# A change to a kernel

A Trainium2 kernel in raw Bass. Each change is traced through the code before it is run; then its result is given, and at the end why.

## The inputs

From the reference program:

~~~python
D_MODEL = 1024
BATCH = 1
SEQ = 128
DEPTH = 2
DEC_BATCH = 1
DEC_SEQ = 256
PAST_LEN = 128
GRID_W = 64
Q_BLOCK = 128
HD = 64
A_HEADS = 6
A_KV = 2
A_WIDTH = A_HEADS * HD
B_HEADS = 6
B_DK = 32
B_WIDTH = B_HEADS * 2 * B_DK
C_WIDTH = 256
D_MIX = A_WIDTH + B_WIDTH + C_WIDTH
SPLITS = (A_HEADS * HD, A_KV * HD, A_KV * HD,
          B_HEADS * 2 * B_DK, B_HEADS * 2 * B_DK, B_WIDTH,
          C_WIDTH, C_WIDTH, C_WIDTH)
D_PROJ = 640 + 1152 + 768
ROPE_BASE = 10000.0
EPS = 1e-6
P_HEADS = 8
N_KEYS = 128
N_EXPERTS = N_KEYS * N_KEYS
P_QDIM = 256
P_HALF = P_QDIM // 2
P_TOPK = 16
P_CHUNK = 128
kernel_name = "hymba_diffusion_peer_step"
_drawn_inputs = setup_inputs
def setup_inputs(seed: int = 0) -> dict:
    key = jax.random.key(seed)
    ks = iter(jax.random.split(key, 40))
    nrm = lambda shape, scale=1.0: jax.random.normal(next(ks), shape, jnp.float32) * scale
    gain = lambda shape: 1.0 + 0.02 * jax.random.normal(next(ks), shape, jnp.float32)
    return {
        "x_prompt": nrm((BATCH, SEQ, D_MODEL)),
        "x_sample": nrm((DEC_BATCH, DEC_SEQ, D_MODEL)),
        "cache_a_k": nrm((DEC_BATCH, DEPTH, PAST_LEN, A_KV, HD)),
        "cache_a_v": nrm((DEC_BATCH, DEPTH, PAST_LEN, A_KV, HD)),
        "cache_b_k": nrm((DEC_BATCH, DEPTH, PAST_LEN, B_HEADS, 2, B_DK)),
        "cache_b_v": nrm((DEC_BATCH, DEPTH, PAST_LEN, B_HEADS, 2 * B_DK)),
        "c": nrm((DEC_BATCH, D_MODEL)),
        "c_ctx": nrm((D_MODEL,)),
        "ada_w": nrm((DEPTH, D_MODEL, 6 * D_MODEL), 0.5 * D_MODEL ** -0.5),
        "ada_b": nrm((DEPTH, 6 * D_MODEL), 0.02),
        "norm1_g": gain((DEPTH, D_MODEL)),
        "norm2_g": gain((DEPTH, D_MODEL)),
        "w_in": nrm((DEPTH, D_MODEL, D_PROJ), D_MODEL ** -0.5),
        "qn_a": gain((DEPTH, HD)),
        "kn_a": gain((DEPTH, HD)),
        "qn_b": gain((DEPTH, B_DK)),
        "kn_b": gain((DEPTH, B_DK)),
        "lam_q1": nrm((DEPTH, B_DK), 0.1),
        "lam_k1": nrm((DEPTH, B_DK), 0.1),
        "lam_q2": nrm((DEPTH, B_DK), 0.1),
        "lam_k2": nrm((DEPTH, B_DK), 0.1),
        "subln_g": gain((DEPTH, 2 * B_DK)),
        "out_norm_a": gain((DEPTH, A_WIDTH)),
        "out_norm_c": gain((DEPTH, C_WIDTH)),
        "conv_w": nrm((DEPTH, 3, C_WIDTH), 3 ** -0.5),
        "conv_b": nrm((DEPTH, C_WIDTH), 0.02),
        "w_out": nrm((DEPTH, D_MIX, D_MODEL), D_MIX ** -0.5),
        "peer_wq": nrm((DEPTH, D_MODEL, P_HEADS * P_QDIM), D_MODEL ** -0.5),
        "peer_keys": nrm((DEPTH, P_HEADS, 2, N_KEYS, P_HALF), P_HALF ** -0.5),
        "peer_u": nrm((DEPTH, N_EXPERTS, D_MODEL), D_MODEL ** -0.5),
        "peer_v": nrm((DEPTH, N_EXPERTS, D_MODEL), 1.0),
    }
def setup_inputs(seed=0):
    import zlib
    import numpy as np
    out = dict(_drawn_inputs(seed))
    spreads = {}
    factors = {'qn_a': 4.522,
     'kn_a': 2.785,
     'qn_b': 4.898,
     'lam_q1': 4.209,
     'lam_q2': 4.907,
     'lam_k2': 4.772,
     'subln_g': 3.103,
     'out_norm_a': 3.056,
     'out_norm_c': 3.379,
     'conv_b': 3.322,
     'cache_a_k': 8.0,
     'cache_a_v': 8.0}
    for name, (base, spread) in spreads.items():
        noise = np.random.default_rng([zlib.crc32(name.encode()), seed]).standard_normal(out[name].shape)
        drawn = base * np.exp(spread * noise) if base else spread * noise
        out[name] = __import__('jax').numpy.asarray(drawn.astype(out[name].dtype))
    for name, factor in factors.items():
        out[name] = (out[name] * factor).astype(out[name].dtype)
    return out
~~~

## The kernel

This version passes the check below. Parts that the changes do not touch are left out, as marked.

~~~python
from contextlib import ExitStack
import numpy as np
import concourse.bass as bass
from concourse import mybir
F32 = mybir.dt.float32
U32 = mybir.dt.uint32
ALU = mybir.AluOpType
ACT = mybir.ActivationFunctionType
AXX = mybir.AxisListType.X
P = 128
DM = 1024
KC = DM // P
DEPTH = 2
T = 3
COND = (1, 0, 0)
P_TILES, S_TILES = (0,), (1, 2)
EPS = 1e-6
HD, DK = 64, 32
A_HEADS, A_KV, B_HEADS, CW = 6, 2, 6, 256
AW, BW = A_HEADS * HD, B_HEADS * HD
# ... lines 21 to 28 left out
P_HEADS, TOPK = 8, 16
# ... lines 30 to 33 left out
NB = 512
ADA_CHUNKS = 6 * DM // NB
IN_CHUNKS = DPROJ // NB
OUT_CHUNKS = DM // NB
Q_CHUNKS = P_HEADS * 2 * P // NB
WRING = 2
RING_HOMES = 3
HOMES = WRING + RING_HOMES
HOME_ROWS = KC * NB // DM
UNIT_HEADS = P_HEADS // 2
UNIT = UNIT_HEADS * TOPK
UNITS_ALL = DEPTH * T * 2
RING = 14
LEAD = 14
LAG = 12
QUADS = 4
QROWS = P // QUADS
PER = P // UNIT
PARTS = 4
# ... lines 53 to 58 stand in the diff
HEADS = A_HEADS + B_HEADS
QK_PARTS = 4
# ... lines 61 to 64 left out
def steps(tiles):
    nt = len(tiles)
    kinds = ["norm"] * nt
    kinds += ["proj"] * (QK_CHUNKS * nt)
    kinds += (["late_proj"] + ["qk"] * QK_BESIDE) * ((IN_CHUNKS - QK_CHUNKS) * nt)
    kinds += ["keys_t"] * (1 if tiles == P_TILES else 3)
    kinds += (["tile"] + ["head"] * HEADS + ["last", "tile"]) * nt
    return kinds + ["out"] * (OUT_CHUNKS * nt) + ["norm"] * nt + ["qk"] + ["pq"] * 16
# ... lines 73 to 78 stand in the diff
PARAMS = {}
_at = 0
# ... lines 81 to 86 left out
C_ZERO, C_ID, C_IOTA, C_EPS, C_PLUS = 0, P, 3 * P, 3 * P + TOPK, 3 * P + TOPK + 1
C_PICK = C_PLUS + 3
N_CONST = C_PICK + ROWS
COND_AT, COND_COLS = 5, 5 + QROWS
# ... lines 91 to 94 left out
    def __init__(self, engine, sem, base=0, search_may=None):
        self.engine, self.sem, self.base, self.n = engine, sem, base, 0
        self.search_may = search_may
    def after(self, ins):
        self.n += 1
        ins.then_inc(self.sem, 1)
        self.engine.wait_ge(self.sem, self.base + self.n)
# ... lines 102 to 104 left out
class Piece:
    def __init__(self, stage, first=0, last=None, weight=None):
        kinds = steps(stage[1])
        weights = WEIGHTS[stage[1] == P_TILES]
        self.stage = stage
        self.weights = [weight or weights[kind] for kind in kinds[first:last]]
class Beside:
    def __init__(self, pieces, programs, items):
        self.steps = [(programs[piece.stage], weight) for piece in pieces for weight in piece.weights]
        self.share = sum(weight for _, weight in self.steps) / items
        self.due, self.done, self.at = 0.0, 0, 0
# ... lines 116 to 123 left out
            self.step()
    def end(self):
# ... lines 126 to 134 stand in the diff
        return (), 1
    if name == "start":
        return (Piece(P0, 0, split_at(P_TILES)),), 1
# ... lines 138 to 144 stand in the diff
        return (Piece(P1),), 3 * UNIT + 20
# ... lines 146 to 157 stand in the diff
    return order
REST_ITEMS = 40
S0_HALF = 23
S1_HALF = 20
def ada(l, first, last):
    return [("ada", l, n) for n in range(first, last)]
def modulation_plan():
# ... lines 165 to 181 stand in the diff
    order = list(FIRST)
    for l in range(DEPTH):
        for tiles in (P_TILES, S_TILES):
            nt, kinds = len(tiles), steps(tiles)
# ... lines 186 to 192 left out
            for _, _, made in sorted(found, key=lambda f: f[:2]):
                order += made
# ... lines 195 to 205 stand in the diff
    return found, latest
HOME, LATEST = homes()
ADA_ORDER = {which: n for n, which in enumerate(c for c in CHUNKS if c[0] == "ada")}
SAMPLES = [l * T + t for l in range(DEPTH) for t in S_TILES]
HOLD_BEFORE = {2 * tau: tau for tau in SAMPLES}
# ... lines 211 to 219 stand in the diff
    return order
LOOKUPS = lookups()
# ... lines 222 to 224 left out
        for at, _ in enumerate(dense_stages(*stage)):
# ... lines 226 to 229 left out
def start_beside(name, programs):
    some, items = pieces(name)
# ... lines 232 to 234 left out
def build(nc, x_prompt, x_sample, cache_a_k, cache_a_v, cache_b_k, cache_b_v, cond, ada_w, ada_b, norm_g,
          w_in, params, w_out, peer_wq, peer_keys, peer_u, peer_v, const, dense_const,
          y_prompt, y_sample, new_a_k, new_a_v, new_b_k, new_b_v):
    with ExitStack() as ctx:
        def sb(name, shape, dt=F32):
            return ctx.enter_context(nc.sbuf_tensor(name, shape, dt))
        def psum(name):
            return ctx.enter_context(nc.psum_tensor(name, [P, 2 * NB], F32))
        def sem(name):
            return ctx.enter_context(nc.semaphore(name))
        x = sb("x", [P, T, DM])
        consts = sb("consts", [P, N_CONST])
        ident = consts[:, C_ID:C_ID + P]
# ... lines 248 to 269 left out
            def __init__(self, tiles):
                n, first = len(tiles), tiles[0]
                self.slots = slots = 1 if n == 1 else 3
                self.at = first * P_HEADS * 2 * N_KEYS
                self.h_at = first * DM
                self.probs = self.take(5 * slots * P).rearrange("p (r n) -> p r n", r=5)
                self.probsT = self.take(2 * slots * P).rearrange("p (r n) -> p r n", r=2)
                self.conv_u = proj[:, 0:n, CI:CB]
                if n == 1:
                    kT = self.take(4 * P)
                    self.qT = self.take_h(6 * P)
                else:
                    self.past_va = self.take(P)
                    self.past_vb = self.take(BW)
                    self.qT = self.take(6 * P)
                    kT = self.take_h(4 * slots * P)
                    self.past_ka = self.take_h(P)
                    self.past_kb = self.take_h(BW)
                self.qT = self.qT.rearrange("p (c n) -> p c n", c=6)
                self.kT = kT.rearrange("p (c j n) -> p c j n", c=4, j=slots)
                assert self.at <= (first + n) * P_HEADS * 2 * N_KEYS and self.h_at <= (first + n) * DM
# ... lines 291 to 299 left out
        def home(c):
# ... lines 301 to 303 left out
            rows = ring[:, (h - WRING) * HOME_ROWS:(h - WRING + 1) * HOME_ROWS, :].rearrange("p r d -> p (r d)")
            return rows.rearrange("p (k n) -> p k n", k=KC)
        work_of = {P_TILES: Work(P_TILES), S_TILES: Work(S_TILES)}
        sumsq = sb("sumsq", [P, 4])
# ... lines 308 to 314 stand in the diff
        merge_ms = sb("merge_ms", [P, 8])
# ... lines 316 to 319 left out
        hit = sb("hit", [P, 2, TOPK, TOPK])
        cand = hit[:, 0]
# ... lines 322 to 336 stand in the diff
        coef = sb("coef", [P, PER, UNIT])
        turned = sb("turned", [P, P])
        turned_rows = sb("turned_rows", [P, UNIT])
        ps_acc = psum("ps_acc")
        ps_mb = psum("ps_mb")
        ps_mm = psum("ps_mm")
# ... lines 343 to 353 left out
        def scores_at(l, tiles, g, n):
            return mm(0, n) if tight(l, tiles) else mm(g, n)
        def probs_at(l, tiles, head, n):
# ... lines 357 to 362 stand in the diff
            return 1 if tight(l, tiles) else 2
        const_loaded = sem("const_loaded")
        x_loaded = sem("x_loaded")
        w_full = [sem(f"w_full{i}") for i in range(HOMES)]
# ... lines 367 to 394 left out
        score_mm = sem("score_mm")
        negmax_ready = sem("negmax_ready")
# ... lines 397 to 413 left out
        pq_ready = sem("pq_ready")
        ps_done = sem("ps_done")
        ps_ready = sem("ps_ready")
        picks_ready = sem("picks_ready")
# ... lines 418 to 425 left out
        tanh_ready = sem("tanh_ready")
# ... lines 427 to 432 stand in the diff
        acc_copied = sem("acc_copied")
# ... lines 434 to 442 left out
        def pcol(name):
            a, b = PARAMS[name]
            return par[:, a:b]
        def probs_slot(head, second=0):
# ... lines 447 to 451 left out
        def group_nth(l, tiles, i=0, per=1):
            return (l * 2 + (tiles == S_TILES)) * per + i + 1
# ... lines 454 to 544 left out
        def _(pool):
            pool.memset(mods[:].rearrange("p l d -> p (l d)"), 0.0).then_inc(mods_zero, 1)
            def base(tau):
                return float(tau // T * N_EXPERTS)
            def take_head(n):
                tau, h = n // P_HEADS, n % P_HEADS
                pool.wait_ge(picks_ready, n + 1)
                pool.sem_inc(gather_may, 1)
                pool.tensor_scalar(u_rows[:, n % 2, :], picks[:, n // UNIT_HEADS % 4, 0, n % UNIT_HEADS, :], base(tau), None, ALU.add).then_inc(picks_taken, 1)
# ... lines 554 to 562 stand in the diff
            def free_slot(place):
                home_of, row = divmod(place, HOME_ROWS)
                if home_of < RING_HOMES and row == 0:
                    pool.wait_ge(*used(LATEST[WRING + home_of]))
# ... lines 567 to 574 left out
            for place, (table, n) in enumerate(LOOKUPS):
                if table == "u":
                    if n % TOPK == 0:
                        take_head(n // TOPK)
                    src, rows = peer_u, u_rows[:, n // TOPK % 2, n % TOPK:n % TOPK + 1]
                else:
# ... lines 581 to 587 stand in the diff
        @block.tensor
        def _(pe):
# ... lines 590 to 624 left out
            def norm(l, tiles, stage):
                for j, t in enumerate(tiles):
# ... lines 627 to 632 left out
                    src = merged[:] if stage == 0 else h2[:, t, :]
# ... lines 634 to 637 left out
            def dense_stages(l, tiles):
                w_, nt = work_of[tiles], len(tiles)
                nk = w_.slots
                if l or tiles == S_TILES:
                    pe.wait_ge(ps_ready, group_nth(l, tiles, -1, 16))
                if l and tiles == S_TILES:
                    pe.wait_ge(u_used, l * 2 * T * UNIT)
                yield from norm(l, tiles, 0)
                pe.wait_ge(hT_ready, nth(l, tiles, 2, nt - 1))
                for n in range(IN_CHUNKS):
                    w = arrived("in", l, tiles, n)
# ... lines 649 to 674 left out
                for j, t in enumerate(tiles):
# ... lines 676 to 703 left out
                    def transpose_probs(head):
# ... lines 705 to 709 left out
                        if head >= buffers(l, tiles):
                            pe.wait_ge(pT_ready, nth(l, tiles, HEADS, j * HEADS + head - buffers(l, tiles)))
# ... lines 712 to 714 left out
                    def weigh_values(head):
# ... lines 716 to 721 stand in the diff
                                v = proj[:, s, VA + kv:VA + kv + HD] if s < nt else w_.past_va[:, kv:kv + HD]
# ... lines 723 to 731 left out
                    for head in range(HEADS):
# ... lines 733 to 736 left out
                        if head + 1 < HEADS and tight(l, tiles):
# ... lines 738 to 743 stand in the diff
                    weigh_values(HEADS - 1)
                    yield "last"
                    pe.wait_ge(merged_ready, nth(l, tiles, 1, j))
                    pe.wait_ge(pT_ready, nth(l, tiles, HEADS, (j + 1) * HEADS - 1))
                    for k in range(KC):
                        last = pe.transpose(transposed(l, tiles)[:, k * P:(k + 1) * P], merged[:, k * P:(k + 1) * P], ident)
                    last.then_inc(mergedT_mm, 1)
                    yield "tile"
                pe.wait_ge(mergedT_ready, nth(l, tiles, 1, nt - 1))
                for n in range(OUT_CHUNKS):
                    w = arrived("out", l, tiles, n)
                    for j, t in enumerate(tiles):
                        i = n * nt + j
                        if i >= 2:
                            pe.wait_ge(x_mixed, nth(l, tiles, OUT_CHUNKS, i - 2))
                        for k in range(KC):
                            pe.matmul(mm(i), hT[:, k, j * P:(j + 1) * P], w[:, k, :], start=(k == 0), stop=(k == KC - 1))
                        broadcast(ps_mb[:, (i % 2) * NB:(i % 2 + 1) * NB], l, t, GATE1, n0=n, n=1).then_inc(out_mm, 1)
                        yield "out"
                pe.wait_ge(x_mixed, nth(l, tiles, OUT_CHUNKS, OUT_CHUNKS * nt - 1))
                yield from norm(l, tiles, 1)
                pe.wait_ge(hT_ready, nth(l, tiles, 2, 2 * nt - 1))
                pe.wait_ge(keys_ready, group_nth(l, tiles))
                yield "qk"
                def half_scores(i):
# ... lines 769 to 774 stand in the diff
                    last.then_inc(ps_done, 1)
                for i in range(16):
                    if i % 4 == 0:
                        w = arrived("q", l, tiles, i // 4)
                    if i >= 2:
                        pe.wait_ge(pq_ready, group_nth(l, tiles, i - 2, 16))
                    for k in range(KC):
                        last = pe.matmul(mm(i, nt * P), w[:, k, (i % 4) * P:(i % 4 + 1) * P], hT[:, k, 0:nt * P],
                                         start=(k == 0), stop=(k == KC - 1))
# ... lines 784 to 792 stand in the diff
                pe.wait_ge(mod_added, DEPTH * ADA_CHUNKS)
                pe.wait_ge(coef_ready, unit + 1)
                if half:
# ... lines 796 to 805 stand in the diff
                for k in range(QUADS):
                    pe.wait_ge(row_full[slot("v", n + k)], landed("v", n + k))
                r = i // QUADS
                for b in range(2):
                    for k in range(QUADS):
                        at = (k * PART // QUADS + r % (PART // QUADS) + 1) * QROWS - PER - PER * r
                        last = pe.matmul(ps_acc[QROWS * k:QROWS * (k + 1), b * NB:(b + 1) * NB],
                                         coef_cols[:, i // PART % 2, at:at + QROWS], ring[:, slot("v", n + k), b * NB:(b + 1) * NB],
                                         start=(r == 0), stop=(r == UNIT // QUADS - 1), tile_position=(0, QROWS * k))
                last.then_inc(v_used, QUADS)
# ... lines 816 to 823 left out
            for g in segments():
# ... lines 825 to 840 stand in the diff
        @block.scalar
        def _(act):
            step = Steps(act, act_step)
            act.wait_ge(const_loaded, 3 * 16)
            act.activation(cond_work[:, 1], cond_work[:, 0], ACT.Exp, scale=-1.0).then_inc(cond_exp, 1)
# ... lines 846 to 857 left out
            def dense_stages(l, tiles):
# ... lines 859 to 898 left out
                for j in range(nt):
                    act.wait_ge(qT_mm, nth(l, tiles, 1, j))
                    act.activation(w_.qT, transposed(l, tiles)[:, 0:6 * P].rearrange("p (c n) -> p c n", c=6), ACT.Copy).then_inc(qT_ready, 1)
                    def exps(head):
                        for second, u in enumerate(units(head)):
                            g = j * UNITS + u
                            act.wait_ge(negmax_ready, nth(l, tiles, UNITS, g))
                            if not second and head >= 3:
                                act.wait_ge(pT_mm, nth(l, tiles, HEADS, j * HEADS + head - 3))
# ... lines 908 to 914 stand in the diff
                        if head >= 2:
                            act.wait_ge(pv_done, nth(l, tiles, HEADS, j * HEADS + head - 2))
                        act.activation(w_.probsT[:, head % 2, 0:nk * P], probs_at(l, tiles, head, nk * P), ACT.Copy).then_inc(pT_ready, 1)
                    exps(0)
                    yield "tile"
                    for head in range(HEADS):
                        if head:
# ... lines 922 to 927 stand in the diff
                    act.wait_ge(merge_meansq, nth(l, tiles, 1, j))
                    act.activation(merge_root[:], merge_ms[:], ACT.Sqrt).then_inc(merge_rooted, 1)
                    act.wait_ge(mergedT_mm, nth(l, tiles, 1, j))
                    act.activation(hT[:, :, j * P:(j + 1) * P], transposed(l, tiles)[:].rearrange("p (k n) -> p k n", k=KC),
                                   ACT.Copy).then_inc(mergedT_ready, 1)
# ... lines 933 to 949 left out
                def copy_scores(i):
# ... lines 951 to 953 left out
                    act.activation(to, key_scores_at(l, tiles, i, nt * P).rearrange("p (t n) -> p t n", t=nt), ACT.Copy).then_inc(ps_ready, 1)
                for i in range(16):
                    act.wait_ge(pq_mm, group_nth(l, tiles, i, 16))
                    if i >= 4:
                        act.wait_ge(ps_done, group_nth(l, tiles, i - 4, 16))
# ... lines 959 to 964 stand in the diff
            def gate_exps(unit):
                act.wait_ge(gate_diff, unit + 1)
                act.activation(gates_of(unit), poly[:], ACT.Exp).then_inc(gate_exp, 1)
# ... lines 968 to 981 stand in the diff
                if part == 0:
                    act.wait_ge(turned_ready, unit + 1)
                if n >= 2:
                    act.wait_ge(v_used, (n - 1) * PART)
                else:
                    act.wait_ge(cols_zero, 1)
                for j in range(PER):
                    rows = slice(j * UNIT, (j + 1) * UNIT)
                    at = QROWS - PER + j
                    cols = coef_cols[rows, n % 2, at:at + PART * QROWS]
                    cols = cols.rearrange("p (g r z) -> p g r z", g=QUADS, z=QROWS)[:, :, :, 0]
                    src = turned[rows, :].rearrange("p (g r z) -> p g r z", g=QUADS, z=PER)
                    src = src[:, :, part * PART // QUADS:(part + 1) * PART // QUADS, j]
                    last = act.activation(cols, src, ACT.Copy)
                last.then_inc(cols_ready, 1)
# ... lines 997 to 1009 left out
            for g in segments():
# ... lines 1011 to 1033 stand in the diff
                    if held_next is not None:
                        hold_rows(held_next)
        @block.vector
        def _(dve):
# ... lines 1038 to 1078 left out
            def dense_stages(l, tiles):
                w_, nt = work_of[tiles], len(tiles)
                nk = w_.slots
                neg_lam = lam_work[:, 5:6]
                yield from norm(l, tiles, 0)
# ... lines 1084 to 1089 stand in the diff
                                                        ALU.mult, ALU.add, lam_work[:, 1:2]))
                    dve.sem_inc(lam_sums, 1)
                def queries_and_keys():
# ... lines 1093 to 1105 left out
                    for j, t in enumerate(tiles):
# ... lines 1107 to 1112 left out
                        for v, gain in ((va[:, 0:A_HEADS], "qn_a"), (va[:, A_HEADS:], "kn_a"),
                                        (vb[:, 0:2 * B_HEADS], "qn_b"), (vb[:, 2 * B_HEADS:], "kn_b")):
                            last = dve.tensor_tensor(v, v, rowwise(v, pcol(gain)), ALU.mult)
# ... lines 1116 to 1119 left out
                        else:
                            table = dense[:, (t - 1) * ROPE_W:t * ROPE_W]
                            for v, cos, sin, d in ((va, table[:, 0:HD], table[:, HD:2 * HD], HD),
# ... lines 1123 to 1125 left out
                                for axis in range(2):
                                    for half in range(2):
                                        at, other = (2 * axis + half) * q, (2 * axis + 1 - half) * q
                                        last = dve.tensor_tensor(turned[:, :, at:at + q], v[:, :, other:other + q],
# ... lines 1130 to 1152 left out
                for j in range(nk):
                    yield "keys_t"
                for j, t in enumerate(tiles):
# ... lines 1156 to 1173 stand in the diff
                        dve.wait_ge(mergedT_mm, nth(l, tiles, 1, j - 1))
                    yc = merged[:, AW + BW:]
# ... lines 1176 to 1196 left out
                    dve.wait_ge(pv_done, nth(l, tiles, HEADS, (j + 1) * HEADS - 1))
                    ya = merged[:, 0:AW]
                    ya_heads = ya.rearrange("p (h d) -> p h d", d=HD)
                    yb = merged[:, AW:AW + BW]
# ... lines 1201 to 1207 stand in the diff
                    step.after(dve.tensor_tensor(squares, yb, yb, ALU.mult))
                    step.after(dve.tensor_reduce(merge_ms[:, 2:8], squares.rearrange("p (h d) -> p h d", d=HD), AXX, ALU.add))
# ... lines 1210 to 1237 left out
            def route(n):
# ... lines 1239 to 1245 left out
                for lo, src in ((0, scores), (8, st_rest)):
# ... lines 1247 to 1253 left out
                    if lo == 0:
                        for c in range(2):
                            half = src[:, c * N_KEYS:(c + 1) * N_KEYS]
# ... lines 1257 to 1263 stand in the diff
                flat = cand.rearrange("p a b -> p (a b)")
                step.before_search(dve.max(top[:, 0:8], flat))
# ... lines 1266 to 1269 left out
                step.after(dve.max_index(pair_pos[:, 8:16], top[:, 8:16], st_rest))
# ... lines 1271 to 1283 stand in the diff
                                         op0=ALU.mult, op1=ALU.add).then_inc(picks_ready, 1)
# ... lines 1285 to 1333 left out
            for g in segments():
# ... lines 1335 to 1341 stand in the diff
                        while routed < g.u * UNIT_HEADS + AHEAD:
# ... lines 1343 to 1363 left out
                if g.last:
                    side.end()
                    if g.beside == "p1":
                        for _ in range(P_HEADS):
# ... lines 1368 to 1374 stand in the diff
    parts = []
    for dim in (HD, DK):
# ... lines 1377 to 1439 left out
~~~

## The check

Each version is built for the chip and then run in the instruction-level simulator with its race detector on. The run must end, and the outputs must be finite and agree with the reference within bounds. A version can fail by a data race, a semaphore race, a deadlock, NaN or inf, wrong values, a read of memory that it has not written, or a refusal by the build. The simulator fills memory that was never written with NaN and refuses most reads of bytes that still belong to an earlier tile. The race detector takes semaphore waits and drains, with what follows from them, as order. Queue order serves between TensorE's matmuls and transposes, except in the row-tile case below; on another engine it does not order a compute instruction's write after an earlier compute instruction's read, whatever the distance. It also counts as data races, when nothing orders them, two engines on one PSUM bank and 32-partition quadrant, reads included; two matmuls from different row tiles of one tiling mode into one bank and quadrant; and two Pool instructions in which different Q7 cores both read or both write the same 16 partitions, the cores being counted from each operand's start partition. A wait on an engine's compute instruction covers its earlier compute instructions. Most reads of SBUF or PSUM bytes last written under another tensor's name are refused, padding included.

## Change 1, to the kernel above

~~~diff
--- before.py
+++ after.py
@@ -53,6 +53,10 @@
 PART = UNIT // PARTS
 SPREAD = PART * QROWS + QROWS
 GATE_AT = UNIT - 12
+EARLY_ROWS = (1, 5, 7, 11)
+ROWS_AT = UNIT - 8
+ROWS_HEAD = 2
+ROWS_PQ = 9
 AHEAD = 2
 ROWS = 12
 UNITS = A_HEADS + 2 * B_HEADS
@@ -73,6 +77,10 @@
 FIRST_PQ = 2 * AHEAD + 1
 def split_at(tiles):
     return len(steps(tiles)) - 16 + FIRST_PQ
+def after_out(tiles):
+    return steps(tiles).index("out") + OUT_CHUNKS * len(tiles)
+SPARSE = 2 * QUADS
+EARLY, LATE = (0, UNIT // 2), (UNIT // 2, UNIT)
 GELU_A = 0.044715
 GELU_B = float(np.sqrt(2.0 / np.pi))
 NEG = -3.0e38
@@ -126,9 +134,20 @@
         while self.at < len(self.steps):
             self.step()
 class Segment:
-    def __init__(self, u, v, beside=None, last=False):
+    def __init__(self, u, v, beside=None, last=False, rows=(0, UNIT)):
         self.u, self.v, self.beside, self.last = u, v, beside, last
+        self.first_row, self.end_row = rows
+        self.items = UNIT if u is not None else self.end_row - self.first_row
+        self.begins = v is not None and self.first_row == 0
+        self.ends = v is not None and self.end_row == UNIT
+        self.lag = LAG if u is not None and self.begins else 0
         self.next_u = None
+    def rows_added(self, i):
+        if self.v is None:
+            return None
+        if self.u is not None and self.first_row:
+            return self.first_row + i // SPARSE * QUADS if i % SPARSE == SPARSE - 1 else None
+        return self.first_row + i - self.lag - QUADS + 1 if i % QUADS == QUADS - 1 and i >= self.lag else None
 P0, S0, P1, S1 = (0, P_TILES), (0, S_TILES), (1, P_TILES), (1, S_TILES)
 def pieces(name):
     if name is None:
@@ -138,7 +157,9 @@
     if name == "s0_first":
         return (Piece(P0, split_at(P_TILES), None, 2.5), Piece(S0, 0, S0_HALF)), UNIT
     if name == "s0_last":
-        return (Piece(S0, S0_HALF, split_at(S_TILES)),), UNIT
+        return (Piece(S0, S0_HALF, after_out(S_TILES)),), UNIT
+    if name == "s0_end":
+        return (Piece(S0, after_out(S_TILES), split_at(S_TILES)),), UNIT // 2
     if name == "s0_rest":
         return (Piece(S0, split_at(S_TILES)),), REST_ITEMS
     if name == "p1":
@@ -146,12 +167,16 @@
     if name == "s1_first":
         return (Piece(S1, 0, S1_HALF),), UNIT
     if name == "s1_last":
-        return (Piece(S1, S1_HALF, split_at(S_TILES)),), UNIT
+        return (Piece(S1, S1_HALF, after_out(S_TILES)),), UNIT
+    if name == "s1_end":
+        return (Piece(S1, after_out(S_TILES), split_at(S_TILES)),), UNIT // 2
     return (Piece(S1, split_at(S_TILES)),), REST_ITEMS
 def segments():
-    order = (Segment(0, None, "s0_first", True), Segment(1, 0, "s0_last", True), Segment(2, 1, "s0_rest", True),
+    order = (Segment(0, None, "s0_first", True), Segment(1, 0, "s0_last", True),
+             Segment(None, 1, "s0_end", True, EARLY), Segment(2, 1, "s0_rest", True, LATE),
             Segment(3, 2, "p1"), Segment(4, 3, "p1"), Segment(5, 4, "p1"), Segment(None, 5, "p1", True),
-            Segment(6, None, "s1_first", True), Segment(7, 6, "s1_last", True), Segment(8, 7, "s1_rest", True),
+            Segment(6, None, "s1_first", True), Segment(7, 6, "s1_last", True),
+             Segment(None, 7, "s1_end", True, EARLY), Segment(8, 7, "s1_rest", True, LATE),
             Segment(9, 8), Segment(10, 9), Segment(11, 10), Segment(None, 11))
     for g, after in zip(order, order[1:]):
         g.next_u = after.u
@@ -165,17 +190,18 @@
     rest = ada(0, 4, ADA_CHUNKS) + ada(1, 0, ADA_CHUNKS)
     kinds = steps(P_TILES)
     heads = kinds.index("head")
-    out = kinds.index("out")
-    pq = kinds.index("pq")
-    places = [kinds.index("keys_t") - 1] * 2 + list(range(heads, heads + HEADS)) + [kinds.index("last")] * 2
-    places += [out + 1, out + 2, pq + 7, pq + 11]
-    prompt = {}
-    for at, which in zip(places, rest, strict=True):
+    places = [kinds.index("keys_t") - 1] * 2 + list(range(heads, heads + 10)) + [kinds.index("last")]
+    prompt, sample = {}, {}
+    for at, which in zip(places, rest):
         prompt.setdefault(at, []).append(which)
         if which == ("ada", 0, 9):
             prompt[at].append(("gain", 1))
-    prompt[places[-1]].append(("gain", 2))
-    return {P0: prompt}
+    keys_t = steps(S_TILES).index("keys_t")
+    places = [keys_t - 3] + [keys_t - 2] * 2 + [keys_t - 1] * 2 + [keys_t, keys_t + 1]
+    for at, which in zip(places, rest[13:], strict=True):
+        sample.setdefault(at, []).append(which)
+    sample[places[-1]].append(("gain", 2))
+    return {P0: prompt, S0: sample}
 FIRST = ada(0, 0, 4) + [("gain", 0)]
 PLAN = modulation_plan()
 def chunks():
@@ -195,11 +221,12 @@
     return order
 CHUNKS = chunks()
 CHUNK = {which: c for c, which in enumerate(CHUNKS)}
-FIRST_Q = CHUNK["q", 0, P_TILES, 0]
+FIRST_OUT, FIRST_Q = CHUNK["out", 0, P_TILES, 0], CHUNK["q", 0, P_TILES, 0]
 def homes():
     latest, times, found = [None] * HOMES, [0] * HOMES, []
     for c in range(len(CHUNKS)):
-        h = min(range(HOMES if c < FIRST_Q else WRING), key=lambda i: -1 if latest[i] is None else latest[i])
+        some = range(WRING) if c >= FIRST_Q else range(WRING, HOMES) if c >= FIRST_OUT else range(HOMES)
+        h = min(some, key=lambda i: -1 if latest[i] is None else latest[i])
         times[h] += 1
         found.append((h, times[h], latest[h]))
         latest[h] = c
@@ -211,9 +238,19 @@
 def lookups():
     order = []
     for g in segments():
-        lead = 0 if g.u is None or g.v is None else LEAD
+        if g.u is not None and g.v is not None and g.first_row:
+            for i in range(UNIT):
+                order.append(("u", g.u * UNIT + i))
+                r = g.rows_added(i)
+                if r is not None:
+                    order += [("v", g.v * UNIT + r + k) for k in range(QUADS)]
+            continue
+        if g.u is None:
+            order += [("v", g.v * UNIT + r) for r in range(g.first_row, g.end_row)]
+            continue
+        lead = 0 if g.v is None else LEAD
         for i in range(UNIT + lead):
-            if g.u is not None and i < UNIT:
+            if i < UNIT:
                 order.append(("u", g.u * UNIT + i))
             if g.v is not None and i >= lead:
                 order.append(("v", g.v * UNIT + i - lead))
@@ -308,7 +345,6 @@
         rstd = sb("rstd", [P, 4])
         qk_ms = sb("qk_ms", [P, 2, GA + GB])
         qk_root = sb("qk_root", [P, 2, GA + GB])
-        rowmax = sb("rowmax", [P, UNITS])
         negmax = sb("negmax", [P, UNITS])
         rowsum = sb("rowsum", [P, UNITS])
         rinv = sb("rinv", [P, UNITS])
@@ -322,15 +358,13 @@
         st_rest = hit[:, 1].rearrange("p a b -> p (a b)")
         half_top = sb("half_top", [P, 2, TOPK])
         half_idx = sb("half_idx", [P, 2, TOPK], U32)
-        half_idx_f = sb("half_idx_f", [P, 2, TOPK])
         pair_top = sb("pair_top", [P, 2, P_HEADS, TOPK])
         pair_pos = sb("pair_pos", [P, TOPK], U32)
         pair_ab = sb("pair_ab", [P, 2, TOPK], U32)
-        pair_ab_f = sb("pair_ab_f", [P, 2, TOPK])
         pair_key = sb("pair_key", [P, 2, TOPK])
         picks = sb("picks", [P, 4, PER, UNIT_HEADS, TOPK])
         u_rows = sb("u_rows", [P, 2, TOPK], U32)
-        v_rows = sb("v_rows", [P, UNIT], U32)
+        v_rows = sb("v_rows", [P, 2, UNIT], U32)
         gate_sum = sb("gate_sum", [P, UNIT_HEADS])
         dots = sb("dots", [P, 2, UNIT])
         poly = sb("poly", [P, UNIT])
@@ -357,6 +391,13 @@
             return mm(1, n) if tight(l, tiles) else tr(head, n)
         def key_scores_at(l, tiles, i, n):
             return tr(i, n) if (l, tiles) == P0 else ps_mb[:, (i % 2) * NB:(i % 2) * NB + n]
+        def rows_at(unit):
+            if unit not in EARLY_ROWS:
+                return ps_acc[:, P:2 * P]
+            return ps_mm[:, 0:P] if unit == UNITS_ALL - 1 else ps_mb[:, NB:NB + P]
+        def early_row(l, tiles):
+            unit = l * 2 * T + 1
+            return unit if tiles == S_TILES and unit in EARLY_ROWS else None
         def conv_up(l, tiles):
             return ps_mb[:, CW:2 * CW] if tight(l, tiles) else ps_mb[:, NB:NB + CW]
         def buffers(l, tiles):
@@ -427,6 +468,8 @@
         coef_ready = sem("coef_ready")
         turned_mm = sem("turned_mm")
         turned_ready = sem("turned_ready")
+        rows_mm = sem("rows_mm")
+        rows_ready = sem("rows_ready")
         rows_taken = sem("rows_taken")
         cols_zero = sem("cols_zero")
         cols_ready = sem("cols_ready")
@@ -554,9 +597,9 @@
                 pool.wait_ge(picks_taken, n + 1)
                 pool.sem_inc(gather_may, 1)
             def take_unit(unit):
-                pool.wait_ge(turned_ready, unit + 1)
+                pool.wait_ge(rows_ready, unit + 1)
                 pool.sem_inc(gather_may, 1)
-                pool.tensor_scalar(v_rows[:], turned_rows[:], base(unit // 2), None, ALU.add).then_inc(rows_taken, 1)
+                pool.tensor_scalar(v_rows[:, unit % 2, :], turned_rows[:], base(unit // 2), None, ALU.add).then_inc(rows_taken, 1)
                 pool.wait_ge(rows_taken, unit + 1)
                 pool.sem_inc(gather_may, 1)
             known = {"u": 0, "v": 0}
@@ -581,7 +624,7 @@
                     if n % UNIT == 0:
                         take_unit(n // UNIT)
                     i = pair_of(n % UNIT)
-                    src, rows = peer_v, v_rows[:, i:i + 1]
+                    src, rows = peer_v, v_rows[:, n // UNIT % 2, i:i + 1]
                 free_slot(place)
                 pool.indirect_dma_start(ring[:, place % RING, :], None, src,
                                         bass.IndirectOffsetOnAxis(ap=rows, axis=0)).then_inc(row_full[place % RING], 16)
@@ -716,6 +759,8 @@
                         pe.wait_ge(pT_ready, nth(l, tiles, HEADS, j * HEADS + head))
                         if head == 0:
                             pe.wait_ge(conv_read, nth(l, tiles, 1, j))
+                        if head == A_HEADS and j == nt - 1 and early_row(l, tiles) is not None:
+                            pe.wait_ge(rows_ready, early_row(l, tiles) + 1)
                         for s in range(nk):
                             if head < A_HEADS:
                                 col, kv = head * HD, (head // 3) * HD
@@ -738,6 +783,8 @@
                             scores(head + 1)
                         if head >= 2:
                             weigh_values(head - 2)
+                        if early_row(l, tiles) is not None and j == nt - 1 and head == ROWS_HEAD:
+                            turn_rows(early_row(l, tiles))
                         yield "head"
                     transpose_probs(HEADS - 1)
                     weigh_values(HEADS - 2)
@@ -769,6 +816,8 @@
                     pe.wait_ge(pq_ready, group_nth(l, tiles, i, 16))
                     if i >= 2:
                         pe.wait_ge(ps_ready, group_nth(l, tiles, i - 2, 16))
+                    if (l, tiles) == P1 and i == ROWS_PQ:
+                        pe.wait_ge(rows_ready, 2 * T)
                     for j in range(nt):
                         last = pe.matmul(key_scores_at(l, tiles, i, nt * P)[:, j * P:(j + 1) * P], pqT[:, i % 4, j * P:(j + 1) * P], keysT[:, i, :],
                                          start=True, stop=True)
@@ -784,9 +833,16 @@
                     last.then_inc(pq_mm, 1)
                     if i:
                         half_scores(i - 1)
+                    if (l, tiles) == P1 and i == ROWS_PQ:
+                        pe.wait_ge(ps_ready, group_nth(l, tiles, i - 2, 16))
+                        turn_rows(2 * T - 1)
                     if i == 15:
                         half_scores(15)
                     yield "pq"
+            def turn_rows(unit):
+                pe.wait_ge(picks_ready, (unit + 1) * UNIT_HEADS)
+                chosen = picks[:, unit % 4].rearrange("p z h k -> p (z h k)")
+                pe.transpose(rows_at(unit), chosen, ident).then_inc(rows_mm, 1)
             def turn(unit):
                 tau, half = unit // 2, unit % 2
                 made["turned"] += 1
@@ -796,10 +852,12 @@
                     pe.wait_ge(acc_copied, tau + 1)
                 elif tau:
                     pe.wait_ge(x_fed, tau)
-                chosen = picks[:, unit % 4].rearrange("p z h k -> p (z h k)")
-                pe.transpose(ps_acc[:, 0:P], coef[:].rearrange("p z k -> p (z k)"), ident)
-                pe.transpose(ps_acc[:, P:2 * P], chosen, ident).then_inc(turned_mm, 1)
+                pe.transpose(ps_acc[:, 0:P], coef[:].rearrange("p z k -> p (z k)"), ident).then_inc(turned_mm, 1)
+                if unit not in EARLY_ROWS:
+                    turn_rows(unit)
             def add_rows(unit, i):
+                if i == 0:
+                    pe.wait_ge(rows_ready, unit + 1)
                 if i % PART == 0:
                     pe.wait_ge(cols_ready, unit * PARTS + i // PART + 1)
                 n = unit * UNIT + i
@@ -825,16 +883,19 @@
                 if g.beside != of:
                     of = g.beside
                     side = start_beside(of, programs)
-                lag = 0 if g.u is None else LAG
-                if g.v is not None:
+                if g.begins:
                     turn(g.v)
-                for i in range(UNIT):
+                for i in range(g.items):
                     side.item()
-                    if g.v is not None and i % QUADS == QUADS - 1 and i >= lag:
-                        add_rows(g.v, i - lag - QUADS + 1)
-                for i in range(UNIT - lag if g.v is not None else UNIT, UNIT, QUADS):
-                    add_rows(g.v, i)
-                if g.v is not None and g.v % 2:
+                    if g.u == UNITS_ALL - 1 and i == ROWS_AT:
+                        pe.wait_ge(pq_ready, group_nth(*S1, 15, 16))
+                        turn_rows(g.u)
+                    r = g.rows_added(i)
+                    if r is not None:
+                        add_rows(g.v, r)
+                for r in range(UNIT - g.lag if g.begins else UNIT, UNIT, QUADS):
+                    add_rows(g.v, r)
+                if g.ends and g.v % 2:
                     gate_sum_rows(g.v // 2)
                 if g.last:
                     side.end()
@@ -908,7 +969,6 @@
                             if second and head - 2 >= A_HEADS:
                                 act.wait_ge(mix_ready, nth(l, tiles, B_HEADS, j * B_HEADS + head - 2 - A_HEADS))
                             act.activation(w_.probs[:, probs_slot(head, second), 0:nk * P], scores_at(l, tiles, g, nk * P), ACT.Exp, bias=negmax[:, u:u + 1],
-                                           scale=float(HD if u < A_HEADS else DK) ** -0.5,
                                            accum_out=rowsum[:, u:u + 1]).then_inc(exp_ready, 1)
                     def copy_probsT(head):
                         act.wait_ge(pT_mm, nth(l, tiles, HEADS, j * HEADS + head))
@@ -922,6 +982,8 @@
                             copy_probsT(head - 1)
                         if head + 1 < HEADS:
                             exps(head + 1)
+                        if early_row(l, tiles) is not None and j == nt - 1 and head == ROWS_HEAD:
+                            copy_rows(early_row(l, tiles))
                         yield "head"
                     copy_probsT(HEADS - 1)
                     yield "last"
@@ -959,6 +1021,8 @@
                     act.activation(pqT[:, i % 4, 0:nt * P], mm(i, nt * P), ACT.Copy).then_inc(pq_ready, 1)
                     if i:
                         copy_scores(i - 1)
+                    if (l, tiles) == P1 and i == ROWS_PQ:
+                        copy_rows(2 * T - 1)
                     if i == 15:
                         copy_scores(i)
                     yield "pq"
@@ -968,14 +1032,20 @@
             def gelu_tanh(unit):
                 act.wait_ge(poly_ready, unit + 1)
                 act.activation(poly[:], poly[:], ACT.Tanh, scale=GELU_B).then_inc(tanh_ready, 1)
+            def copy_rows(unit):
+                act.wait_ge(rows_mm, unit + 1)
+                if unit:
+                    act.wait_ge(rows_taken, unit)
+                for j in range(PER):
+                    rows = slice(j * UNIT, (j + 1) * UNIT)
+                    last = act.activation(turned_rows[rows, :], rows_at(unit)[rows, j:P:PER], ACT.Copy)
+                last.then_inc(rows_ready, 1)
             def copy_turned(unit):
+                if unit not in EARLY_ROWS:
+                    copy_rows(unit)
                 act.wait_ge(turned_mm, unit + 1)
                 if unit:
                     act.wait_ge(cols_ready, unit * PARTS)
-                    act.wait_ge(rows_taken, unit)
-                for j in range(PER):
-                    rows = slice(j * UNIT, (j + 1) * UNIT)
-                    act.activation(turned_rows[rows, :], ps_acc[rows, P + j:2 * P:PER], ACT.Copy)
                 act.activation(turned[:], ps_acc[:, 0:P], ACT.Copy).then_inc(turned_ready, 1)
             def spread(unit, part):
                 n = unit * PARTS + part
@@ -1011,23 +1081,26 @@
                 if g.beside != of:
                     of = g.beside
                     side = start_beside(of, programs)
-                lag = 0 if g.u is None else LAG
-                if g.v is not None:
+                if g.begins:
                     copy_turned(g.v)
                     spread(g.v, 0)
                     spread(g.v, 1)
-                for i in range(UNIT):
+                elif g.v is not None:
+                    spread(g.v, PARTS - 1)
+                for i in range(g.items):
                     side.item()
                     if g.u is not None and i == GATE_AT:
                         gate_exps(g.u)
-                    if g.v is not None and i in (PART + 1 + lag, 2 * PART + 1 + lag):
-                        spread(g.v, (i - lag) // PART + 1)
+                    if g.u == UNITS_ALL - 1 and i == ROWS_AT:
+                        copy_rows(g.u)
+                    if g.begins and i in (PART + 1 + g.lag, 2 * PART + 1 + g.lag):
+                        spread(g.v, (i - g.lag) // PART + 1)
                 if g.u is not None:
                     gelu_tanh(g.u)
                 held_next = HOLD_BEFORE.get(g.next_u)
                 if held_next is not None and not g.last:
                     hold_rows(held_next)
-                if g.v is not None and g.v % 2 == 0:
+                if g.ends and g.v % 2 == 0:
                     copy_sum(g.v)
                 if g.last:
                     side.end()
@@ -1084,6 +1157,8 @@
                 if tiles == P_TILES:
                     dve.wait_ge(params_loaded, (l + 1) * 32)
                     dve.tensor_copy(layer_base[:, l:l + 1], pcol("depth")[:, 2:3])
+                    dve.tensor_scalar(pcol("qn_a"), pcol("qn_a"), float(HD) ** -0.5, None, ALU.mult)
+                    step.after(dve.tensor_scalar(pcol("qn_b"), pcol("qn_b"), float(DK) ** -0.5, None, ALU.mult))
                     dve.tensor_tensor_reduce(scratch[:, 0:DK], pcol("lam_q1"), pcol("lam_k1"), 1.0, 0.0, ALU.mult, ALU.add,
                                              lam_work[:, 0:1])
                     step.after(dve.tensor_tensor_reduce(scratch[:, DK:2 * DK], pcol("lam_q2"), pcol("lam_k2"), 1.0, 0.0,
@@ -1156,18 +1231,16 @@
                     def maxima(head):
                         for u in units(head):
                             dve.wait_ge(score_mm, nth(l, tiles, UNITS, j * UNITS + u))
-                            step.after(dve.tensor_reduce(rowmax[:, u:u + 1], scores_at(l, tiles, j * UNITS + u, nk * P), AXX, ALU.max))
-                            dve.tensor_scalar(negmax[:, u:u + 1], rowmax[:, u:u + 1],
-                                              -float(HD if u < A_HEADS else DK) ** -0.5, None,
-                                              ALU.mult).then_inc(negmax_ready, 1)
+                            dve.tensor_reduce(negmax[:, u:u + 1], scores_at(l, tiles, j * UNITS + u, nk * P), AXX, ALU.max,
+                                              negate=True).then_inc(negmax_ready, 1)
                     def mix(head):
                         u = units(head)[0]
                         g = j * UNITS + u
                         dve.wait_ge(exp_ready, nth(l, tiles, UNITS, g + 1))
                         step.after(dve.reciprocal(rinv[:, u:u + 2], rowsum[:, u:u + 2]))
-                        dve.tensor_tensor(rinv[:, u + 1:u + 2], rinv[:, u + 1:u + 2], neg_lam, ALU.mult)
                         first = w_.probs[:, probs_slot(head), 0:nk * P]
-                        step.after(dve.tensor_scalar(first, first, rinv[:, u:u + 1], None, ALU.mult))
+                        step.after(dve.tensor_scalar(rinv[:, u + 1:u + 2], rinv[:, u + 1:u + 2], rowsum[:, u:u + 1], neg_lam,
+                                                     ALU.mult, ALU.mult))
                         dve.scalar_tensor_tensor(out=first, in0=w_.probs[:, probs_slot(head, 1), 0:nk * P], scalar=rinv[:, u + 1:u + 2],
                                                  in1=first, op0=ALU.mult, op1=ALU.add).then_inc(mix_ready, 1)
                     if j:
@@ -1201,7 +1274,8 @@
                     yb_heads = yb.rearrange("p (h d) -> p h d", d=HD)
                     dve.tensor_tensor(ya_heads, ps_mb[:, 0:AW].rearrange("p (h d) -> p h d", d=HD),
                                       rinv[:, 0:A_HEADS].unsqueeze(2).broadcast_to(ya_heads.shape), ALU.mult)
-                    step.after(dve.tensor_copy(yb, ps_mb[:, NB:NB + BW]))
+                    step.after(dve.tensor_tensor(yb_heads, ps_mb[:, NB:NB + BW].rearrange("p (h d) -> p h d", d=HD),
+                                                 rinv[:, A_HEADS:UNITS:2].unsqueeze(2).broadcast_to(yb_heads.shape), ALU.mult))
                     dve.tensor_tensor_reduce(scratch[:, 0:AW], ya, ya, 1.0, 0.0, ALU.mult, ALU.add, merge_ms[:, 0:1])
                     dve.tensor_tensor_reduce(scratch[:, AW:AW + CW], yc, yc, 1.0, 0.0, ALU.mult, ALU.add, merge_ms[:, 1:2])
                     squares = scratch[:, AW + CW:AW + CW + BW]
@@ -1257,7 +1331,6 @@
                             last = dve.match_replace(st_rest[:, c * N_KEYS:(c + 1) * N_KEYS], half_top[:, c, 0:8], half, NEG)
                     step.before_search(last)
                     yield
-                dve.tensor_copy(half_idx_f[:], half_idx[:])
                 step.before_search(dve.tensor_tensor(cand, half_top[:, 0].unsqueeze(2).broadcast_to(cand.shape),
                                                      half_top[:, 1].unsqueeze(1).broadcast_to(cand.shape), ALU.add))
                 yield
@@ -1271,13 +1344,12 @@
                 yield
                 dve.tensor_scalar(pair_ab[:, 0], pair_pos[:], 4, None, ALU.logical_shift_right)
                 step.after(dve.tensor_scalar(pair_ab[:, 1], pair_pos[:], TOPK - 1, None, ALU.bitwise_and))
-                step.after(dve.tensor_copy(pair_ab_f[:], pair_ab[:]))
                 step.after(dve.tensor_tensor(hit[:], iota16.unsqueeze(1).unsqueeze(1).broadcast_to(hit.shape),
-                                             pair_ab_f[:].unsqueeze(3).broadcast_to(hit.shape), ALU.is_equal))
-                step.after(dve.tensor_tensor(hit[:], hit[:], half_idx_f[:].unsqueeze(2).broadcast_to(hit.shape), ALU.mult))
+                                             pair_ab[:].unsqueeze(3).broadcast_to(hit.shape), ALU.is_equal))
+                step.after(dve.tensor_tensor(hit[:], hit[:], half_idx[:].unsqueeze(2).broadcast_to(hit.shape), ALU.mult))
                 step.after(dve.tensor_reduce(pair_key[:], hit[:], AXX, ALU.add))
                 if h == 0 and tau >= 2:
-                    dve.wait_ge(turned_mm, 2 * (tau - 1))
+                    dve.wait_ge(rows_mm, 2 * (tau - 1))
                 to = picks[:, n // UNIT_HEADS % 4, :, h % UNIT_HEADS, :]
                 key = pair_key[:].unsqueeze(2).broadcast_to([P, 2, PER, TOPK])
                 dve.scalar_tensor_tensor(out=to, in0=key[:, 0], scalar=float(N_KEYS), in1=key[:, 1],
@@ -1335,7 +1407,7 @@
                 if g.beside != of:
                     of = g.beside
                     side = start_beside(of, programs)
-                for i in range(UNIT):
+                for i in range(g.items):
                     if g.u is not None and i == 0:
                         for _ in routing:
                             pass
@@ -1368,7 +1440,7 @@
                             for _ in route(routed):
                                 pass
                             routed += 1
-                if g.v is not None and g.v % 2:
+                if g.ends and g.v % 2:
                     feed(g.v // 2)
 def rope_tables():
     tokens = np.arange(2 * P)
~~~

### Trace

1. The hunks in the diff's order.
- Constants EARLY_ROWS=(1,5,7,11), ROWS_AT=56, ROWS_HEAD=2, ROWS_PQ=9; after_out, SPARSE=8, EARLY=(0,32), LATE=(32,64).
- Segment gains rows, items, begins, ends, lag and rows_added. s0_last and s1_last end after "out". New s0_end and s1_end run over 32 items, and units 1 and 7 are split in two.
- modulation_plan moves 7 ada chunks into S0. homes gives chunks from FIRST_OUT to FIRST_Q the ring homes. lookups is reordered.
- rowmax, half_idx_f and pair_ab_f go; v_rows becomes [P,2,64].
- rows_at picks ps_acc, ps_mb bank 1 or ps_mm bank 0. New semaphores are rows_mm and rows_ready.
- Pool's take_unit waits on rows_ready.
- PE: turn_rows, plus waits in weigh_values, half_scores and add_rows.
- ACT: Exp without scale, copy_rows, changed spread places.
- DVE: q gains scaled, negated max, new mix, yb multiplied by rinv, integer operands in route, wait on rows_mm, loops over g.items.

2. Modulation counts. rest holds 8+12=20 chunks. The prompt places are 2+10+1=13 and the sample places 1+2+2+1+1=7, matching `rest[13:]` under strict zip. ("ada",0,9) is rest[5], inside the prompt. turn(0) waits `mod_added, DEPTH * ADA_CHUNKS` = 24 at the start of Segment(1,0). The last ada sits at keys_t+1 of S0, and S0_HALF is 23. QK_CHUNKS and QK_BESIDE are left out; with 3 and 1 or 2, keys_t is 16 or 20, so the place is at most 21 and within s0_first.

3. Homes. P0's out and keys chunks take homes 2..4. `free_slot` waits on `LATEST[WRING + home_of]`, which is computed from the same table, so the first gather into those rows waits for the new last user. P0's q chunks then alternate on homes 0 and 1. No gather is needed by P0 before its out chunks, so that wait makes no circle.

4. Split unit, first trips. EARLY for unit 1: u None, lag 0, items 32. rows_added(3)=0, (7)=4, (31)=28. The tail range is (64,64), empty. LATE with u=2: i=7 gives 32, i=15 gives 36, i=63 gives 60. Lookups emit v 64..95, then 8 u and 4 v per group, 12 places in a ring of 14. The order agrees with DVE taking u and PE taking v.

5. Are the columns spread in time? In EARLY, ACT does spread 0 and 1, then at i=17 spread(1,2), n=6, waiting v_used 5*16=80; PE has 64+16=80 after i=15. The trip at 33 never comes. LATE begins with spread(1,3), n=7, waiting 96=64+32, which EARLY supplies. Row 48 waits cols_ready 1*4+3+1=8, given by that spread. Segment(1,0) keeps lag 12: i=15 gives row 0, and rows 52..60 follow the loop.

6. Hold, copy and feed. EARLY's next_u is 2, HOLD_BEFORE has 2, and EARLY is last, so hold_rows runs in the g.last branch. gate_sum_rows and feed use `g.ends`, so tau 0 closes once, after LATE. copy_sum(0) stays at the end of Segment(1,0).

7. PSUM for units 1 and 7. turn_rows runs at j=1, head 2, after weigh_values(0), which waited conv_read for this tile; bank 1 of ps_mb is then free, and DVE's read of tile 0's yb is earlier on DVE than that conv_read. A-head values go to columns 0..383, bank 0. The first B head waits `rows_ready, early_row + 1`, so ACT's read is over. ACT reaches copy_rows after exps(3), whose scores PE issued before turn_rows. No circle between these two.

8. Could picks_ready 8 hang PE for unit 1? DVE must finish head 7 in Segment(1,0) without needing scores that PE issues after turn_rows. Two heads of unit 1, the AHEAD ones, are already routed at the segment's start, leaving heads 6 and 7. The turn lies near item 30 to 34 of 64 by unweighted steps. The routing cadence and WEIGHTS are left out, so the margin cannot be fixed. Unit 7 needs 32 picks, all routed at the end of "p1".

9. Unit 5. PE at i=9 has just issued half_scores(8) into bank 0; it waits ps_ready for 7, then transposes into bank 1. half_scores(9) waits rows_ready 6. The turn must precede add_rows(5,0), item 195 of P1's 212. Six pq steps follow it; about 4.6 items per step puts it near 180. It also follows turn(4) at item 128, so the rows_mm order holds unless the hidden weights are extreme.

10. Unit 11. At i=56 PE waits pq_ready of S1's step 15, which frees ps_mm. ACT's copy_rows comes at the same i. Its wait rows_taken 11 is unit 10's take, which is early in that segment.

11. Who protects v_rows slot unit%2? Unit 5 overwrites slot 1, read by unit 3's gathers. rows_ready 6 follows rows_mm 6, which on PE follows all add_rows(3) with their row_full waits. Units 7 and 11 likewise follow 5 and 9. turned_rows is guarded by `rows_taken, unit`.

12. picks reuse. tau=2 waits rows_mm 2, covering units 0 and 1. Pool's read of unit 1 is no longer implied by that, but DVE consumed unit 1's u rows earlier, and each row_full follows picks_taken. Ordered.

13. Non-early units. PE writes both transposes into ps_acc bank 0; ACT first waits rows_mm, after both, then reads. Early units read columns 0..127 after turned_mm, and add_rows waits cols_ready. No shared-bank access is left open.

14. Attention arithmetic. q is scaled by HD^-0.5 or DK^-0.5 once per layer load, closed by step.after, and S reuses it; k is untouched, so the cache outputs stay. mix gives p1 + p2·(s1/s2)·neg_lam, and rinv columns 6,8..16 (six of them) finish it at yb. Both pointer scalars are fp32. ACT rewrites rowsum only after a later negmax_ready, which covers mix.

15. Route. half_idx and pair_ab are uint32 stream inputs. The Trainium skill, in its Vector engine page, says integer operands are converted to fp32 and are exact below 2^24; values here are under 128. Their next writers come after step.after on the readers.

16. Forecast. No race or wrong value follows from the printed lines. The riskiest new access is the picks transpose into ps_mb bank 1 during attention, closed by the conv_read wait before it and `pe.wait_ge(rows_ready, early_row(l, tiles) + 1)` after it. What remains is a possible hang at picks_ready 8 or at P1's turn, through hidden weights. A pass is expected.

Verdict before the run: it passes the check (chance of passing: 71 in 100).

### Result

The version passed the check. It also gave the right result on a Trainium2 chip.

## Why change 1 passed

A near version failed with a data race:

~~~text
PsumBankConflict: PSUM bank conflict (core 0): DVE READ(ps_mm) and the earlier PE WRITE(ps_mm) both use PSUM bank 4, partitions 0-31, and nothing orders them: the earlier instruction is PE instruction #814 and engine DVE is only synchronized with PE instructions through #806.
Prior Instruction I-8211 :  PE Matmult wait:S[picks_ready]>=8 out=[dt.float32@ps_mm_set+384:[[1024, 128], [1, 128]]] in=[dt.float32@consts_set+128:[[416, 128], [1, 128]], dt.float32@picks_set+128:[[512, 128], [1, 128]]] start_tensor_calc=True stop_tensor_calc=True is_transpose=True tile_size=(128, 128) tile_position=(0, 0)  update:S[rows_mm]++1
[cut]
~~~

From that version to this one (the hunks that bear on the fault; 6 others are left out):

~~~diff
--- before.py
+++ after.py
@@ -56,5 +56,6 @@
 EARLY_ROWS = (1, 5, 7, 11)
 ROWS_AT = UNIT - 8
-ROWS_HEAD = 7
+ROWS_HEAD = 2
+ROWS_PQ = 9
 AHEAD = 2
 ROWS = 12
@@ -392,5 +393,7 @@
             return tr(i, n) if (l, tiles) == P0 else ps_mb[:, (i % 2) * NB:(i % 2) * NB + n]
         def rows_at(unit):
-            return ps_mm[:, NB - P:NB] if unit in EARLY_ROWS else ps_acc[:, P:2 * P]
+            if unit not in EARLY_ROWS:
+                return ps_acc[:, P:2 * P]
+            return ps_mm[:, 0:P] if unit == UNITS_ALL - 1 else ps_mb[:, NB:NB + P]
         def early_row(l, tiles):
             unit = l * 2 * T + 1
@@ -758,4 +760,6 @@
                         if head == 0:
                             pe.wait_ge(conv_read, nth(l, tiles, 1, j))
+                        if head == A_HEADS and j == nt - 1 and early_row(l, tiles) is not None:
+                            pe.wait_ge(rows_ready, early_row(l, tiles) + 1)
                         for s in range(nk):
                             if head < A_HEADS:
@@ -794,6 +798,4 @@
                     yield "tile"
                 pe.wait_ge(mergedT_ready, nth(l, tiles, 1, nt - 1))
-                if early_row(l, tiles) is not None:
-                    pe.wait_ge(rows_ready, early_row(l, tiles) + 1)
                 for n in range(OUT_CHUNKS):
                     w = arrived("out", l, tiles, n)
~~~

The easiest break is unit 1's picks transpose, issued in the middle of S0's attention. In the near version `rows_at` returned `ps_mm[:, NB - P:NB]`. The message shows that write (`ps_mm_set+384`, wait `picks_ready` >= 8, so unit 1) as PE instruction #814, in bank 4. A DVE read of that bank was ordered only after PE through #806. The reader is not named. It is likely `maxima`, whose `tensor_reduce` reads `scores_at`, which returns `mm(g, n)` in `ps_mm` when the stage is not tight. Disjoint columns do not help: by the message and the PSUM page, bank and quadrant decide.

This version returns `ps_mb[:, NB:NB + P]` for units 1, 5 and 7, and issues the S-stage turn at `ROWS_HEAD = 2`. For unit 1, `weigh_values(0)` has then already waited `conv_read` for that tile, and A-head values occupy columns 0 to 383, the other bank. The first B head would write bank 1, and `pe.wait_ge(rows_ready, early_row(l, tiles) + 1)` at `head == A_HEADS` holds it until ACT has copied. The near version had that wait only before the out chunks.

The trace in hindsight. The forecast was right. Step 7 decided it: it placed the transpose in bank 1 of `ps_mb`, after `conv_read` and before the first B head, with a wait on each side. It did not discuss why `ps_mm` would be unsafe there. Steps 8 and 9 rested on weights and routing cadence that are left out, and step 2 on guessed `QK_CHUNKS` and `QK_BESIDE`. The pass settles, for this program, the doubts about a hang at `picks_ready` 8 and at P1's turn. Recounted: 24 ada chunks, `v_used` 80 and 96, `cols_ready` 8, P1's add at item 195.

To carry over. When a transpose is moved early into a PSUM bank that attention also uses, list every engine's access to that bank and quadrant around its new place, whatever the columns, and find one wait before the write and one before the bank's next user.
